# A change to a kernel

A Trainium2 kernel in raw Bass. Each change is traced through the code before it is run; then its result is given, and at the end why.

## The inputs

From the reference program:

~~~python
D_MODEL = 1024
BATCH = 1
SEQ = 256
DEPTH = 1
CTX_LEN = 256
GRID_W = 64
D_RNN = 1024
RNN_HEADS = 4
RNN_HEAD_DIM = D_RNN // RNN_HEADS
CONV_W = 4
LRU_C = 8.0
D_POOL = 1024
POOL_WINDOWS = (2, 4, 8, 16)
POOL_GROUP = D_POOL // len(POOL_WINDOWS)
IN_COLS = 2 * D_RNN + D_POOL + 2 * D_MODEL
N_EXPERTS = 32
TOP_K = 4
D_FF = 1024
SWIGLU_LIMIT = 7.0
SWIGLU_ALPHA = 1.702
EPS = 1e-6
kernel_name = 'hybrid_rglru_pool_moe_block'
_drawn_inputs = setup_inputs
def setup_inputs(seed: int = 0) -> dict:
    key = jax.random.key(seed)
    ks = iter(jax.random.split(key, 40))
    f32 = jnp.float32
    L = DEPTH
    def nrm(shape, scale):
        return jax.random.normal(next(ks), shape, f32) * scale
    def gain(shape):
        return 1.0 + 0.05 * jax.random.normal(next(ks), shape, f32)
    u = jax.random.uniform(next(ks), (L, 2, D_RNN), f32, minval=0.9, maxval=0.999)
    a0 = u ** (1.0 / LRU_C)
    lam = jnp.log(a0) - jnp.log1p(-a0)
    return {
        'x': nrm((BATCH, SEQ, D_MODEL), 1.0),
        'c': nrm((BATCH, D_MODEL), 1.0),
        'ctx': nrm((BATCH, CTX_LEN, D_MODEL), 1.0),
        'c_ctx': nrm((D_MODEL,), 1.0),
        'w_mod': nrm((L, D_MODEL, 6 * D_MODEL), 0.5 * D_MODEL ** -0.5),
        'b_mod': nrm((L, 6 * D_MODEL), 0.02),
        'norm_pre_mix': gain((L, D_MODEL)),
        'norm_post_mix': gain((L, D_MODEL)),
        'norm_pre_ffn': gain((L, D_MODEL)),
        'norm_post_ffn': gain((L, D_MODEL)),
        'w_in': nrm((L, D_MODEL, IN_COLS), D_MODEL ** -0.5),
        'conv_w': nrm((L, CONV_W, D_RNN), CONV_W ** -0.5),
        'conv_b': nrm((L, D_RNN), 0.02),
        'lru_wa': nrm((L, 2, RNN_HEADS, RNN_HEAD_DIM, RNN_HEAD_DIM), RNN_HEAD_DIM ** -0.5),
        'lru_ba': nrm((L, 2, D_RNN), 0.02),
        'lru_wx': nrm((L, 2, RNN_HEADS, RNN_HEAD_DIM, RNN_HEAD_DIM), RNN_HEAD_DIM ** -0.5),
        'lru_bx': nrm((L, 2, D_RNN), 0.02),
        'lru_lambda': lam,
        'pool_w': nrm((L, len(POOL_WINDOWS), POOL_GROUP, POOL_GROUP), POOL_GROUP ** -0.5),
        'pool_scale': 1.0 + 0.1 * jax.random.normal(next(ks), (L, D_POOL), f32),
        'w_rnn_proj': nrm((L, D_RNN, D_MODEL), D_RNN ** -0.5),
        'w_pool_proj': nrm((L, D_POOL, D_MODEL), D_POOL ** -0.5),
        'w_out': nrm((L, D_MODEL, D_MODEL), D_MODEL ** -0.5),
        'router_w': nrm((L, D_MODEL, N_EXPERTS), D_MODEL ** -0.5),
        'router_b': nrm((L, N_EXPERTS), 0.01),
        'exp_w1': nrm((L, N_EXPERTS, D_MODEL, 2 * D_FF), D_MODEL ** -0.5),
        'exp_b1': nrm((L, N_EXPERTS, 2 * D_FF), 0.02),
        'exp_w2': nrm((L, N_EXPERTS, D_FF, D_MODEL), D_FF ** -0.5),
        'exp_b2': nrm((L, N_EXPERTS, D_MODEL), 0.02),
    }
def setup_inputs(seed=0):
    import zlib
    import numpy as np
    out = dict(_drawn_inputs(seed))
    spreads = {}
    factors = {'norm_post_ffn': 4.13, 'lru_ba': 8.0, 'lru_bx': 8.0, 'exp_b1': 8.0, 'exp_b2': 8.0}
    for name, (base, spread) in spreads.items():
        noise = np.random.default_rng([zlib.crc32(name.encode()), seed]).standard_normal(out[name].shape)
        drawn = base * np.exp(spread * noise) if base else spread * noise
        out[name] = __import__('jax').numpy.asarray(drawn.astype(out[name].dtype))
    for name, factor in factors.items():
        out[name] = (out[name] * factor).astype(out[name].dtype)
    return out
~~~

## The kernel

This version passes the check below. Parts that the changes do not touch are left out, as marked.

~~~python
from contextlib import ExitStack
import numpy as np
import concourse.bass as bass
from concourse import mybir
F32 = mybir.dt.float32
I32 = mybir.dt.int32
U32 = mybir.dt.uint32
ALU = mybir.AluOpType
ACT = mybir.ActivationFunctionType
AX = mybir.AxisListType
ds = bass.ds
P = 128
D = 1024
KT = D // P
SEQ = 256
CTX = 256
TOK = CTX + SEQ
TT = SEQ // P
HEADS = 4
ROW = 64
ROWS = SEQ // ROW
PAD = 8
PROW = ROW + 2 * PAD
CONV = 4
E = 32
TOPK = 4
SLOTS = 64
MORE = 16
FILL = (3, 1, 2)
CPI = 6
FETCHED = 2
TWICE = 15
FOURS = [q for q in range(6, E - 2) if not TWICE <= q <= TWICE + 5]
NP = E + 1
FIXED = NP - 2
LAST = (E - 2) * CPI
ITEMS = NP + MORE
EPS = 1e-6
LIMIT = 7.0
ALPHA = 1.702
CHUNK = 256
CW = KT * CHUNK
BANK = 512
HALF = 512
NSLOT = 18
ACC, TMP, WIN, UT, XC, M2, ROWS_AT = 0, 2, 6, 8, 10, 16, 17
RING_SLOTS = [12, 13, 14, 15]
RING = len(RING_SLOTS)
MOD_SLOTS = [ACC, ACC + 1, TMP, TMP + 1, M2, ROWS_AT, TMP + 2, TMP + 3]
OUT_SLOTS = [XC, XC + 1, ACC, ACC + 1]
PAIRS = [UT, WIN, TMP + 2, TMP, ACC, M2, RING_SLOTS[2], RING_SLOTS[0], XC]
WSLOTS = len(PAIRS)
RING_CHUNKS = 4 + 2 * HEADS + 4 + 12 + 1 + 8
GM_SLOTS = [ROWS_AT, M2, XC, XC + 1]
GM_AT = [0, 1, 0, 1, 0, 1, 0, 2, 3, 0, 2, 3, 0, 2, 3, 0]
GM_EARLY = 7
# ... lines 57 to 59 left out
COL = {}
# ... lines 61 to 65 left out
NVEC = P + 64
# ... lines 67 to 80 left out
def build(nc, I, out):
    ctx = ExitStack()
    with ctx:
        def sb(name, shape, dt=F32):
            return ctx.enter_context(nc.sbuf_tensor(name, shape, dt))
        def sem(name):
            return ctx.enter_context(nc.semaphore(name))
        arena = sb("arena", [P, NSLOT * CW])
        def slot(n, w=CW):
            return arena[:, n * CW:n * CW + w]
        vtokb = sb("vtokb", [P, 2048])
# ... lines 92 to 94 left out
        RB = sb("RB", [P, 1408])
# ... lines 96 to 98 left out
        psum = [ctx.enter_context(nc.psum_tensor(f"bank{b}", [P, BANK], F32)) for b in range(8)]
# ... lines 100 to 115 left out
        b1r = sb("b1r", [P, HALF])
# ... lines 117 to 122 left out
        more = sb("more", [1, 1], I32)
# ... lines 124 to 143 left out
        row = {"g1": slot(ROWS_AT, D), "sc2": arena[:, ROWS_AT * CW + D:(ROWS_AT + 1) * CW], "sh2": b2buf[:, :], "g2": g2row[:, :]}
        ACC_ROWS = [("g1", "sh2"), ("sc2", "g2")]
        o = WIN * CW
        GP = 2 * ROWS * PROW
# ... lines 148 to 150 left out
        CP = CTX + CONV - 1
        xrp = RB[:, 0:4 * CP].rearrange("p (b s t) -> p b s t", b=2, s=2)
        def tmp(n):
            a = TMP * CW + n * 1024
            return arena[:, a:a + 1024].rearrange("p (j t) -> p j t", j=2)
# ... lines 156 to 160 left out
        w1_at = [w.rearrange("p (r n) -> p r n", r=2) for w in wpair]
        w2_at = [w.rearrange("p (r n) -> p r n", r=4) for w in wpair]
# ... lines 163 to 182 left out
        same = RB[0:MORE, 544:576]
# ... lines 184 to 193 left out
        actT = temps[:, 1024:1536].rearrange("p (h j c) -> p h j c", h=2, j=4)
# ... lines 195 to 198 left out
        bselq = bsel[:, :].rearrange("p (q c) -> p q c", q=4)
        ring_landed = [sem(f"ring_landed{r}") for r in range(RING)]
        expert_landed = [sem(f"expert_landed{n}") for n in range(WSLOTS)]
# ... lines 202 to 225 left out
        read_act, read_dve = sem("read_act"), sem("read_dve")
# ... lines 227 to 255 left out
        JOBS = len(read_at)
        TAIL_BANK = {("rk", 0): 6, ("vt", 2): 0, ("vt", 3): 1, ("lg", 1): 7, ("rk", 1): 6}
        BANK_AFTER = {("rk", 0): ("vt", 1), ("lg", 1): ("lg", 0), ("rk", 1): ("rk", 0)}
        def bank_of(kind, n):
            return psum[TAIL_BANK.get((kind, n), 4 + number[kind, n] % 4)]
        def read_of(kind, n):
            reader, count = read_at[number[kind, n]]
            return (read_act if reader == "A" else read_dve), count
        def cols(w, c):
            return w[:, c * CHUNK:(c + 1) * CHUNK].rearrange("(k p) n -> p k n", p=P)
        w_in, w_mod = I["w_in"][0], I["w_mod"][0]
        chunks, chunk_no = [], {}
        for kind, n, _ in plan:
            c = None
            if kind == "xr" and n < 2:
                c = [(w_in[n * HALF:(n + 1) * HALF, 0:HALF].rearrange("(k p) n -> p k n", p=P), 0)]
            elif kind == "xr" and n >= 4 and n % 2 == 0:
                c = [(cols(w_in, n // 2), 0)]
            elif kind == "lru":
                h, d = n // 2, n % 2
                c = [(I[w][0, d, h].rearrange("(k p) n -> p k n", p=P), q * 512)
                     for q, w in enumerate(("lru_wa", "lru_wx"))]
            elif kind in ("gg", "xp", "mr", "mp"):
                c = [(cols(w_in, {"gg": 4, "xp": 8, "mr": 12, "mp": 16}[kind] + n), 0)]
            elif kind == "pw" and n == 0:
                c = [(I["pool_w"][0].rearrange("g (k p) n -> p g k n", p=P), 0)]
            elif kind in ("rp", "pp"):
                c = [(cols(I[{"rp": "w_rnn_proj", "pp": "w_pool_proj"}[kind]][0], n), 0)]
            if c:
                chunk_no[kind, n] = len(chunks)
                chunks.append(c)
        landed, per = [], [0] * RING
# ... lines 288 to 290 left out
        def chunk_of(kind, n):
            return slot(RING_SLOTS[chunk_no[kind, n] % RING])
        def chunk_used(n):
            kind, m = next(key for key, c in chunk_no.items() if c == n)
            if kind == "lru":
                return gates_done, m + 1
            if kind == "xr" and m == 0:
                return rows_used, 1
            if kind == "xr" and m == 1:
                return job_done, number["xr", 3] + 1
            if kind in ("xr", "pw"):
                m += {"xr": 1, "pw": 3}[kind]
            return job_done, number[kind, m] + 1
        NF = len(chunks)
        assert NF == RING_CHUNKS
        assert [chunk_no["rp", c] % RING for c in range(4)] == [1, 2, 3, 0]
        def place_of(i):
            return i if i <= TWICE else i - 1
        def place_done(q):
            return q if q < TWICE else q + 1
        def load_no(i, c):
            return (place_of(i) if isinstance(i, int) else E - 2) * CPI + c
        def slot_of(i, c):
            return load_no(i, c) % WSLOTS
        def by_four(i):
            return isinstance(i, int) and place_of(i) in FOURS
        def is_double(q, c):
            s = (q * CPI + c) % WSLOTS
            return q in FOURS and c in (0, 2) and PAIRS[(s + 1) % WSLOTS] == PAIRS[s] - 2
        signals, counts = [], [0] * WSLOTS
        for n in range(E * CPI - CPI):
            if n % CPI and is_double(n // CPI, n % CPI - 1):
                signals.append(signals[-1])
            else:
                counts[n % WSLOTS] += 16
                signals.append((n % WSLOTS, counts[n % WSLOTS]))
        def landed_at(i, c):
            s, value = signals[load_no(i, c)]
            return expert_landed[s], value if isinstance(i, int) else i * 16 + (value - 16 * FIXED)
        def four_rows(e, c):
            return I["exp_w1"][0, ds(e, 1), c // 2 * 512:(c // 2 + 1) * 512, :].rearrange("a (p r) n -> p (a r) n", r=4)
        def expert_src(e, c):
            if c < 4:
                return I["exp_w1"][0, ds(e, 1), c * 256:(c + 1) * 256, :].rearrange("a (p r) n -> p (a r) n", r=2)
            return I["exp_w2"][0, ds(e, 1), (c - 4) * 512:(c - 3) * 512, :].rearrange("a (p r) n -> p (a r) n", r=4)
        def load_vectors(eng, names):
            for name, n in names:
                src = I[name]
                while len(src.shape) > 1:
                    src = src.rearrange({2: "a b -> (a b)", 3: "a b c -> (a b c)"}[len(src.shape)])
                src = src.rearrange("(r q) -> r q", q=P)
                c = COL[name]
                o = c // P * P
                eng.dma_start(vstage[c - o:c - o + n, o:o + P], src).then_inc(vecs_landed, 16)
        def xrows(src):
            return src.broadcast_to([P, src.shape[-1]])
        block = ctx.enter_context(nc.Block())
        @block.sync
        def _(sp):
            def load_expert(q, e, c):
                s = (q * CPI + c) % WSLOTS
                sp.dma_start((w1_at if c < 4 else w2_at)[s], expert_src(e, c)).then_inc(expert_landed[s], 16)
            def load_by_four(q, e, c):
                s = (q * CPI + c) % WSLOTS
                if c >= 4:
                    load_expert(q, e, c)
                elif is_double(q, c):
                    to = arena[:, (PAIRS[s] - 2) * CW:(PAIRS[s] + 2) * CW].rearrange("p (r n) -> p r n", r=4)
                    sp.dma_start(to, four_rows(e, c)).then_inc(expert_landed[s], 16)
                else:
                    r = 2 * (1 - c % 2)
                    sp.dma_start(w1_at[s], four_rows(e, c)[:, r:r + 2, :]).then_inc(expert_landed[s], 16)
            def load_last(e, c):
                s = ((E - 2) * CPI + c) % WSLOTS
                if c not in tail_half:
                    load_expert(E - 2, e, c)
                    return
                to, src = (w1_at if c < 4 else w2_at)[s], expert_src(e, c)
                m = to.shape[1] // 2
                sp.dma_start(to[:, 0:m, :], src[:, 0:m, :]).then_inc(tail_half[c], 16)
                sp.dma_start(to[:, m:2 * m, :], src[:, m:2 * m, :]).then_inc(expert_landed[s], 16)
            def load_refill(e, c):
                sp.wait_ge(half_used, 1)
                sp.dma_start(w1_at[0][:, 0:1, :], expert_src(e, c)[:, 0:1, :]).then_inc(half_landed, 16)
                sp.wait_ge(w_used, 1)
                sp.dma_start(w1_at[0][:, 1:2, :], expert_src(e, c)[:, 1:2, :]).then_inc(expert_landed[0], 16)
            def load_mod(g):
                for n in range(4):
                    r = slice(n * 256, (n + 1) * 256)
                    for w in range(2):
                        o = w * D + g * HALF
                        sp.dma_start(modw[2 * (2 * g + n // 2) + w][:, n % 2 * 2:n % 2 * 2 + 2, :],
                                     w_mod[r, o:o + HALF].rearrange("(k p) n -> p k n", p=P)).then_inc(mod_landed[4 * g + n], 16)
            for t in range(4):
                src = I["ctx" if t < 2 else "x"][0, t % 2 * P:(t % 2 + 1) * P, :]
                sp.dma_start(xin[:, t, :], src).then_inc(tokens_landed[t], 16)
            load_vectors(sp, (ROWS1 + ROWS2)[1::2])
            for n, parts in enumerate(chunks):
                if n < 2:
                    load_mod(n)
                if n >= RING:
                    sp.wait_ge(*chunk_used(n - RING))
                at = RING_SLOTS[n % RING] * CW
                for src, o in parts:
                    w = int(np.prod(src.shape)) // P
                    dst = arena[:, at + o:at + o + w]
                    if len(src.shape) == 4:
                        dst = dst.rearrange("p (g k n) -> p g k n", g=src.shape[1], k=src.shape[2])
# ... lines 399 to 401 left out
                if n == chunk_no["pp", 2]:
                    sp.wait_ge(job_done, number["mp", 3] + 1)
                    load_expert(0, 0, 0)
                if n == chunk_no["pp", 3]:
                    sp.wait_ge(job_done, number["pw", 3] + 1)
                    load_expert(0, 0, 1)
                if n == chunk_no["rp", 0]:
                    sp.wait_ge(job_done, number["rs", 5] + 1)
# ... lines 410 to 452 left out
            for t in range(TT):
                for half in range(2):
                    r = slice(half * HALF, (half + 1) * HALF)
                    sp.wait_ge(out_ready, 2 * t + half + 1)
                    sp.dma_start(out[0, t * P:(t + 1) * P, r], x1[:, t, r]).then_inc(out_written, 16)
            sp.wait_ge(out_written, 16 * 2 * TT)
        @block.gpsimd
        def _(pool):
            g = nc.gpsimd
            chain = [0]
            def link(ins):
                chain[0] += 1
                ins.then_inc(pool_chain, 1)
                pool.wait_ge(pool_chain, chain[0])
# ... lines 467 to 488 left out
            for n in range(16):
# ... lines 490 to 494 left out
                if q in GM_AT[:n]:
                    pool.wait_ge(gm_done, max(m for m in range(n) if GM_AT[m] == q) + 1)
                pool.dma_start(slot(GM_SLOTS[q]), w_mod[k * P:(k + 1) * P, (h + 1) * CW:(h + 2) * CW]).then_inc(gm_landed[q], 16)
            for g_row, c in (("g1", 2), ("sh2", 3), ("sc2", 4), ("g2", 5)):
                pool.dma_start(brow[g_row], xrows(I["b_mod"][0:1, c * D:(c + 1) * D])).then_inc(brow_landed, 16)
# ... lines 500 to 502 left out
            def bias_rows_of(e):
                one = unit[:, ds(e, 1), :].rearrange("p a q -> p q a").broadcast_to([P, 4, SLOTS])
                g.tensor_copy(bselq, one).then_inc(bsel_ready, 1)
            bias_rows_of(0)
            for i in range(FIXED):
# ... lines 508 to 515 left out
            with pool.Fori(FIXED, last_item) as i:
                pool.wait_ge(w_used, i * CPI + 1)
                bias_rows_of(pool.value_load(tabE[0:1, ds(i + 1, 1)], min_val=0, max_val=E - 1))
        @block.tensor
        def _(pe):
            mm = nc.tensor.matmul
            job = [0]
            def start_job(kind, n):
                m = job[0]
                if (kind, n) in TAIL_BANK:
                    if (kind, n) in BANK_AFTER:
                        pe.wait_ge(*read_of(*BANK_AFTER[kind, n]))
                    else:
                        pe.wait_ge(v_ready, 1)
                    return bank_of(kind, n)
                if m >= 4:
                    reader, count = read_at[m - 4]
                    pe.wait_ge(read_act if reader == "A" else read_dve, count)
                return psum[4 + m % 4]
            def end_job(ins):
                job[0] += 1
                ins.then_inc(job_done, 1)
            def arrive(kind, n):
                c = chunk_no[kind, n]
                pe.wait_ge(ring_landed[c % RING], landed[c])
                return chunk_of(kind, n)
            def wo(t, h, k0=0, k1=KT):
                for k in range(k0, k1):
                    last = mm(psum[2 * t + h][:, :], mgT[:, k, t * P:(t + 1) * P],
                              wo_w[k // 2][:, k % 2, h * HALF:(h + 1) * HALF], start=(k == 0), stop=(k == KT - 1))
                if k1 == KT:
                    last.then_inc(wo_done, 1)
            def fill(b, n, w=BANK):
                for _ in range(n):
                    mm(b[:, 0:w], ones[:, :], slotno[:, 0:w], start=True, stop=True)
            def first_bias():
                pe.wait_ge(late_landed, 16 * 6)
                pe.wait_ge(bsel_ready, 1)
                pe.wait_ge(*read_of("vt", 0))
                bank_read(4)
                bias_products()
            def bias_products():
                for q in range(4):
                    h = q % 2
                    r = slice(q * E, (q + 1) * E)
                    mm(psum[4 + q // 2][h * SLOTS:(h + 1) * SLOTS, :], bselq[r, q, :], b1r[r, :], start=True, stop=False)
            def bank_read(b):
                pe.wait_ge(*read_of(*max((key for key in number if bank_of(*key) is psum[b]), key=lambda key: number[key])))
            def mod_columns(g):
                for k in range(KT):
                    n = 2 * g + k // 4
                    if g == 0 and k == 6:
                        pe.wait_ge(consts_ready, 2)
                        fill(psum[3], 1, 256)
                    pe.wait_ge(mod_landed[4 * g + k // 2], 32)
                    for q in range(2):
                        for w in range(2):
                            c = 32 * (2 * q + w)
                            cols_q = modw[2 * n + w][:, k % 4, :].rearrange("p (j q n) -> p q j n", j=2, q=2)[:, q]
                            last = mm(psum[2 * g][c:c + 32, 0:256], sT[:, 32 * k:32 * k + 32], cols_q,
                                      start=(k == 0), stop=(k == KT - 1))
                    last.then_inc(mod_used, 1)
            def turn_mod(g):
                pe.wait_ge(modrow_ready, g + 1)
                for j in range(2):
                    last = nc.tensor.transpose(psum[2 * g + 1][:, j * P:(j + 1) * P], modrow[g][:, j * P:(j + 1) * P], ident[:, :])
                last.then_inc(mod_turned, 1)
            def xr_rows(j, k):
                pe.wait_ge(uT_act if k % 2 else uT_dve, k // 2 + 1)
                w = chunk_of("xr", k // 4).rearrange("p (k n) -> p k n", k=4)
                return mm(bank_of("xr", j)[:, :], w[:, k % 4, j * P:(j + 1) * P], uT[:, k, :], start=(k == 0), stop=(k == KT - 1))
            pe.wait_ge(consts_ready, 1)
            for kind, n, _ in plan:
                if kind == "lru":
# ... lines 590 to 597 left out
                    for q in range(2):
                        for j in range(2):
                            for k in range(2):
                                last = mm(psum[2 * q + j][:, :], w[:, q, k, j * P:(j + 1) * P],
                                          xc[:, 2 * h + k, :], start=(k == 0), stop=(k == 1))
                    last.then_inc(gates_done, 1)
                    continue
                if kind == "xt" and n % 2 == 0:
                    pe.wait_ge(tok_scaled, n // 2 + 1)
                if kind == "xr" and n == 0:
                    pe.wait_ge(silu_ready, 1)
                    mod_columns(0)
# ... lines 610 to 651 left out
                elif kind in ("xp", "gg", "mr", "mp", "rp", "pp"):
                    if kind == "rp" and n == 0:
                        pe.wait_ge(yrnn_ready, 1)
                    if kind == "rp" and n == 3:
                        pe.wait_ge(gates_read, 2 * HEADS)
                        pe.wait_ge(sh2_ready, 1)
                        mm(psum[3][:, 0:E], ones[:, :], sh2sum, start=True, stop=True).then_inc(rb_summed, 1)
                    if kind == "pp" and n == 0:
                        pe.wait_ge(read_act, read_at[number["pw", 3]][1])
# ... lines 661 to 717 left out
                elif kind == "rk":
# ... lines 719 to 722 left out
                    mm(psum[2][:, 0:E], ones[:, :], mask[:, 0, :], start=True, stop=False)
                    mm(psum[2][:, 0:E], ones[:, :], mask[:, 1, :], start=False, stop=True).then_inc(cnt_done, 1)
            def turn_weights():
                pe.wait_ge(comb_ready, 1)
                pe.wait_ge(*read_of("vt", 2))
                for t in range(TT):
                    last = nc.tensor.transpose(psum[0][0:E, t * P:(t + 1) * P], comb_v[:, t, :], ident[:, :])
                last.then_inc(ct_done, 1)
            def first_gather():
                pe.wait_ge(v_ready, TT)
                pe.wait_ge(sel_ready, 1)
                for q in range(2):
                    r = slice(q * 256, (q + 1) * 256)
                    if q:
                        pe.wait_ge(cnt_read, 1)
                    for t in range(TT):
                        for h in range(2):
                            last = mm(psum[3 - q][h * SLOTS:(h + 1) * SLOTS, r], sel[:, t, :],
                                      vtok[:, t, h * HALF + q * 256:h * HALF + (q + 1) * 256], start=(t == 0), stop=(t == TT - 1))
                    last.then_inc(gather_half, 1)
            def first_turn(q):
                pe.wait_ge(xgt_ready, q + 1)
                if q:
                    bank_read(7)
                for j in range(2 * q, 2 * q + 2):
                    last = nc.tensor.transpose(psum[1 + 6 * q][:, j * P:(j + 1) * P], xgt[:, q * 256 + j % 2:q * 256 + 256:2], ident[:, :])
                last.then_inc(xT_done, 1)
            def gather(n):
                pe.wait_ge(sel_ready, n + 1)
                b = psum[6]
                for t in range(TT):
                    for h in range(2):
                        last = mm(b[h * SLOTS:(h + 1) * SLOTS, :], sel[:, t, :], vtok[:, t, h * HALF:(h + 1) * HALF],
                                  start=(t == 0), stop=(t == TT - 1))
                last.then_inc(gather_done, 1)
            def turn_tokens(n):
                pe.wait_ge(xgt_ready, n + 2)
                b = psum[4]
                for j in range(4):
                    src = xgt[:, j:HALF:4] if by_four(n) else xgt[:, j // 2 * 256 + j % 2:j // 2 * 256 + 256:2]
                    last = nc.tensor.transpose(b[:, j * P:(j + 1) * P], src, ident[:, :])
                last.then_inc(xT_done, 1)
            def arrive_half(i, c):
                if not isinstance(i, int) and c in tail_half:
                    pe.wait_ge(tail_half[c], i * 16 + 16 * (1 - FIXED))
                elif isinstance(i, int) and load_no(i, c) == WSLOTS:
                    pe.wait_ge(half_landed, 16)
                else:
                    pe.wait_ge(*landed_at(i, c))
            def arrive_rest(i, c):
                if (not isinstance(i, int) and c in tail_half) or (isinstance(i, int) and load_no(i, c) == WSLOTS):
                    pe.wait_ge(*landed_at(i, c))
            def first_map(i, first=False):
                for c in range(4):
                    if first and c == 1:
                        turn_weights()
                        pe.wait_ge(xg_ready, 2)
                    s = slot_of(i, c)
                    arrive_half(i, c)
                    for r in range(2):
                        k = 2 * c + r
                        kx = 4 * (c // 2) + 2 * (1 - c % 2) + r if by_four(i) else k
                        if r:
                            arrive_rest(i, c)
                        for q in range(2):
                            for h in range(2):
                                o = q * D + h * HALF
                                last = mm(psum[4 + q][h * SLOTS:(h + 1) * SLOTS, :], xg[:, kx // 4, kx % 4, :],
                                          w1_at[s][:, r, o:o + HALF], start=False, stop=(k == KT - 1))
                        if first and k == 0:
                            last.then_inc(half_used, 1)
                    last.then_inc(w_used, 1)
            def second_map(i):
                for c in range(2):
                    s = slot_of(i, 4 + c)
                    arrive_half(i, 4 + c)
                    for r in range(4):
                        if r == 2:
                            arrive_rest(i, 4 + c)
                        for h in range(2):
                            last = mm(psum[6][h * SLOTS:(h + 1) * SLOTS, :], actT[:, c, r, :],
                                      w2_at[s][:, r, h * HALF:(h + 1) * HALF], start=(c == 0 and r == 0), stop=(c == 1 and r == 3))
                    last.then_inc(w_used, 1)
            def second_map_halves(i):
                for q in range(2):
                    for c in range(2):
                        s = slot_of(i, 4 + c)
                        if q == 0:
                            arrive_half(i, 4 + c)
                        for r in range(4):
                            if q == 0 and r == 2:
                                arrive_rest(i, 4 + c)
                            for h in range(2):
                                o = h * HALF + q * 256
                                last = mm(psum[6 + q][h * SLOTS:(h + 1) * SLOTS, 0:256], actT[:, c, r, :], w2_at[s][:, r, o:o + 256],
                                          start=(c == 0 and r == 0), stop=(c == 1 and r == 3))
                    last.then_inc(y_half, 1)
            def scatter_halves(n):
                pe.wait_ge(gt_ready, n + 1)
                for t in range(TT):
                    for q in range(2):
                        pe.wait_ge(y_ready, n + (1 + q))
                        for h in range(2):
                            r = slice(h * SLOTS, (h + 1) * SLOTS)
                            last = mm(psum[2 * t + h][:, q * 256:(q + 1) * 256], gt[r, t * P:(t + 1) * P], yS[r, q * 256:(q + 1) * 256],
                                      start=False, stop=False, skip_group_check=True)
                    last.then_inc(scatter_done, 1)
            def scatter(n):
                pe.wait_ge(gt_ready, n + 1)
                pe.wait_ge(y_ready, n + 1)
                for t in range(TT):
                    for h in range(2):
                        r = slice(h * SLOTS, (h + 1) * SLOTS)
                        last = mm(psum[2 * t + h][:, :], gt[r, t * P:(t + 1) * P], yS[r, :],
                                  start=False, stop=False, skip_group_check=True)
                    last.then_inc(scatter_done, 1)
            def turn_table():
                pe.wait_ge(table_ready, 1)
                bank_read(7)
                for q in range(2):
                    last = mm(psum[7][0:1, q * MORE:(q + 1) * MORE], tabf[:, q:q + 1], ident[0:MORE, 0:MORE],
                              start=True, stop=True)
                last.then_inc(table_done, 1)
            def sum_g2():
                pe.wait_ge(g2_part, 1)
                for h in range(2):
                    mm(psum[2 + h][:, :], ones[:, :], g2row[:, h * HALF:(h + 1) * HALF], start=True, stop=True).then_inc(g2_summed, 1)
            def bias_rows():
                pe.wait_ge(g2_ready, 2)
                pe.wait_ge(ct_read, 1)
                pe.wait_ge(cnt_read, 1)
                pe.wait_ge(b2_landed, 16)
                for t in range(TT):
                    for half in range(2):
                        mm(psum[2 * t + half][:, :], combT[:, t * P:(t + 1) * P], b2s[:, half * 512:(half + 1) * 512],
                           start=True, stop=False, skip_group_check=True)
            def item(i, first=False, last=False):
                pe.wait_ge(bsel_ready, i + 1)
                pe.wait_ge(xg_ready, 1 if first else i + 2)
                if not first:
                    pe.wait_ge(gt_ready, i)
                    bias_products()
                first_map(i, first)
                if first:
                    turn_table()
                    sum_g2()
                    bank_read(6)
                else:
                    if isinstance(i, int) and i == 1:
                        bias_rows()
                    scatter(i - 1)
                if last:
                    fill(psum[6], 1)
                else:
                    gather(i + 1)
                pe.wait_ge(act_ready, i + 1)
                if first:
                    pe.wait_ge(items_ready, 1)
                for j in range(4):
                    turned = nc.tensor.transpose(psum[7][:, j * P:(j + 1) * P], actf[:, j:HALF:4], ident[:, :])
                turned.then_inc(actT_done, 1)
                if not last:
# ... lines 885 to 899 left out
            first_turn(1)
            item(0, first=True)
            for i in range(1, FIXED):
                item(i)
            last_item = pe.value_load(more[0:1, 0:1], min_val=0, max_val=MORE - 1) + (NP - 1)
            with pe.Fori(FIXED, last_item) as i:
                item(i)
            item(last_item, last=True)
            scatter_halves(last_item)
        @block.scalar
        def _(act):
# ... lines 911 to 913 left out
            def link(ins):
                chain[0] += 1
                ins.then_inc(act_chain, 1)
                act.wait_ge(act_chain, chain[0])
            def job_of(kind, n):
                act.wait_ge(job_done, number[kind, n] + 1)
                return bank_of(kind, n)
# ... lines 921 to 950 left out
            for q in range(4):
                act.dma_start(b1r[q * E:(q + 1) * E, :], I["exp_b1"][0][:, q * HALF:(q + 1) * HALF]).then_inc(late_landed, 16)
            act.dma_start(rw[:, :].rearrange("p (k e) -> p k e", k=KT),
                          I["router_w"][0].rearrange("(k p) e -> p k e", p=P)).then_inc(late_landed, 16)
            act.dma_start(rb[:, :], I["router_b"].broadcast_to([P, E])).then_inc(late_landed, 16)
            act.wait_ge(consts_ready, 2)
            def take_xr(j):
                b = job_of("xr", j)
                if j >= 2:
                    act.wait_ge(conv_done, j - 1)
                a.activation(xrp[:, j % 2, :, 2:2 + CTX], b[:, :].rearrange("p (s t) -> p s t", s=2),
                             ACT.Copy).then_inc(read_act, 1)
# ... lines 963 to 1011 left out
            for n in range(6):
                b = job_of("rs", n)
                r = row[ACC_ROWS[n // 4][n % 4 // 2]]
                a.activation(r[:, n % 2 * HALF:(n % 2 + 1) * HALF], b[:, :], ACT.Copy).then_inc(read_act, 1)
            a.activation(stat[:, 16:18], ones[:, 0:2], ACT.Sqrt).then_inc(act_warm, 1)
            act.wait_ge(act_warm, 1)
# ... lines 1018 to 1021 left out
            def square_mix(t, h):
                act.wait_ge(wo_done, 2 * t + h + 1)
                a.activation(scratch[:, h * HALF:(h + 1) * HALF], psum[2 * t + h][:, :], ACT.Square, scale=0.5,
                             accum_out=small[:, 64 + 2 * t + h:65 + 2 * t + h]).then_inc(ssq2_ready, 1)
                act.wait_ge(ssq2_ready, 2 * t + h + 1)
            def roots(t):
                act.wait_ge(var2, t + 1)
                a.activation(stat[:, 16 + t:17 + t], stat[:, 14 + t:15 + t], ACT.Sqrt).then_inc(root2, 1)
                for h in range(2):
                    n = 2 * t + h
                    act.wait_ge(x1_ready, n + 1)
                    a.activation(scratch[:, h * HALF:(h + 1) * HALF], x1[:, t, h * HALF:(h + 1) * HALF], ACT.Square,
                                 accum_out=small[:, 68 + n:69 + n]).then_inc(ssq3_ready, 1)
                    act.wait_ge(ssq3_ready, n + 1)
                act.wait_ge(var3, t + 1)
                a.activation(stat[:, 24 + t:25 + t], stat[:, 22 + t:23 + t], ACT.Sqrt).then_inc(root3, 1)
            def take_turned(t):
                for q in range(2):
                    b = job_of("vt", 2 * t + q)
                    a.activation(vT[:, 4 * q:4 * q + 4, t * P:(t + 1) * P], b[:, :].rearrange("p (j t) -> p j t", j=4),
                                 ACT.Copy).then_inc(read_act, 1)
# ... lines 1043 to 1054 left out
            def take_first():
                for q in range(2):
                    r = slice(q * 256, (q + 1) * 256)
                    act.wait_ge(gather_half, q + 1)
                    a.activation(xgt[:, r], psum[3 - q][:, r], ACT.Copy).then_inc(xgt_ready, 1)
                for q in range(2):
                    act.wait_ge(xT_done, q + 1)
                    a.activation(xg[:, :, 2 * q:2 * q + 2, :], psum[1 + 6 * q][:, q * 256:(q + 1) * 256].rearrange(
                        "p (j h c) -> p h j c", j=2, h=2), ACT.Copy).then_inc(xg_ready, 1)
            def take_tokens(n):
                act.wait_ge(gather_done, n)
                b = psum[6]
                a.activation(xgt, b[:, :], ACT.Copy).then_inc(xgt_ready, 1)
                act.wait_ge(xT_done, n + 2)
                b = psum[4]
                a.activation(xg, b[:, :].rearrange("p (j h c) -> p h j c", j=4, h=2), ACT.Copy).then_inc(xg_ready, 1)
            def item(i, last=False):
                act.wait_ge(glu_ready, i + 1)
                a.activation(sg, glu, ACT.Sigmoid, scale=ALPHA).then_inc(sig_ready, 1)
                if isinstance(i, int) and i == 0:
                    for h in range(2):
                        act.wait_ge(g2_summed, h + 1)
                        a.activation(g2row[:, h * HALF:(h + 1) * HALF], psum[2 + h][:, :], ACT.Copy).then_inc(g2_ready, 1)
                if not last:
                    take_tokens(i + 1)
# ... lines 1080 to 1096 left out
            item(last_item, last=True)
            def square_out(t, half):
                act.wait_ge(scatter_done, last_item * 2 + (t + 1))
                if half == 0:
                    act.wait_ge(mout_ready, t + 1)
                n = 2 * half + t
                a.activation(glu, psum[2 * t + half][:, :], ACT.Square,
                             accum_out=small[:, 32 + n:33 + n]).then_inc(ssq4_ready, 1)
                act.wait_ge(ssq4_ready, 2 * t + (1 if half else 2))
            def root_out(t):
                act.wait_ge(var4, t + 1)
                a.activation(small[:, 40 + t:41 + t], small[:, 38 + t:39 + t], ACT.Sqrt).then_inc(root4, 1)
# ... lines 1109 to 1116 left out
        def _(dve):
            v = nc.vector
            chain = [0]
            def link(ins):
                chain[0] += 1
                ins.then_inc(dve_chain, 1)
                dve.wait_ge(dve_chain, chain[0])
            def job_of(kind, n):
                dve.wait_ge(job_done, number[kind, n] + 1)
                return bank_of(kind, n)
            def col(name, n=0, w=1):
                return vecT[:, COL[name] + n:COL[name] + n + w]
            def take_turned(n):
                t, q = n // 2, n % 2
                b = job_of("xt", n)
                v.tensor_copy(uT[:, 4 * q:4 * q + 4, t * P:(t + 1) * P], b[:, :].rearrange("p (j t) -> p j t", j=4)).then_inc(read_dve, 1)
# ... lines 1133 to 1147 left out
            L = lambda n: lamw[:, 16 * n:16 * n + 16]
# ... lines 1149 to 1197 left out
            def conv(j):
                dve.wait_ge(read_act, read_at[number["xr", j]][1])
                o = xc[:, j, :].rearrange("p (s t) -> p s t", s=2)
                x = xrp[:, j % 2]
                link(v.tensor_scalar(o, x[:, :, 0:CTX], col("conv_w", j), col("conv_b", j), ALU.mult, ALU.add))
                for w in range(1, CONV):
                    ins = v.scalar_tensor_tensor(o, x[:, :, w:w + CTX], col("conv_w", w * KT + j), o,
                                                 ALU.mult, ALU.add)
                    if w < CONV - 1:
                        link(ins)
                ins.then_inc(conv_done, 1)
            def mod_product(n):
                k, h, q = n // 2, n % 2, GM_AT[n]
                dve.wait_ge(gm_landed[q], 16 * GM_AT[:n + 1].count(q))
                w, s_k = slot(GM_SLOTS[q]), sT[:, 32 * k:32 * k + 1]
                if k == 0:
                    v.tensor_scalar(acc[h], w, s_k, None, ALU.mult).then_inc(gm_done, 1)
                else:
                    dve.wait_ge(gm_done, n - 1)
                    v.scalar_tensor_tensor(acc[h], w, s_k, acc[h], ALU.mult, ALU.add).then_inc(gm_done, 1)
# ... lines 1218 to 1318 left out
            def one_hot(e, r):
                for t in range(TT):
                    ins = v.tensor_scalar(sel[:, t, :], slotno[:, ds(r * 128, SLOTS)], rank[:, ds(e + t * E, 1)], None,
                                          ALU.is_equal)
                ins.then_inc(sel_ready, 1)
            def weighted(e, r):
                for t in range(TT):
                    ins = v.tensor_scalar(selw[:, t, :], slotno[:, ds(r * 128, 128)], rank[:, ds(e + t * E, 1)],
                                          comb[:, ds(e + t * E, 1)], ALU.is_equal, ALU.mult)
                ins.then_inc(selw_ready, 1)
            ib = ecol[:, 0:E].rearrange("p (k e) -> p k e", k=1).broadcast_to([P, TOPK, E])
            def mix_half(t, h):
                dve.wait_ge(ssq2_ready, 2 * t + h + 1)
                r = slice(h * HALF, (h + 1) * HALF)
                return v.tensor_tensor(mG[:, t, r], psum[2 * t + h][:, :], row["g1"][:, r], ALU.mult)
# ... lines 1334 to 1372 left out
            def take_rank(t):
                b = job_of("rk", t)
                dve.wait_ge(mask_ready, t + 1)
                ins = v.scalar_tensor_tensor(rank_v[:, t, :], b[:, 0:E], 1.0, mask[:, t, :], ALU.add, ALU.mult)
                ins.then_inc(read_dve, 1)
                dve.wait_ge(*((read_dve, read_at[number["rk", t]][1])))
# ... lines 1379 to 1440 left out
            STEPS = 2
            def item(i, last=False):
                def step(ins, n):
                    ins.then_inc(dve_chain, 1)
                    dve.wait_ge(dve_chain, i * STEPS + (base + n))
# ... lines 1446 to 1465 left out
                dve.wait_ge(actT_done, i + 1)
                v.tensor_copy(actT, psum[7][:, :].rearrange("p (j h c) -> p h j c", j=4, h=2)).then_inc(actT_ready, 1)
                if not last:
                    dve.wait_ge(spread_done, i + 1)
# ... lines 1470 to 1478 left out
            def then(ins):
                tail[0] += 1
                ins.then_inc(tail_chain, 1)
                dve.wait_ge(tail_chain, tail[0])
            def mout_half(t, half):
                if half:
                    dve.wait_ge(ssq4_ready, 2 * t + 1)
                else:
                    dve.wait_ge(scatter_done, last_item * 2 + (t + 1))
                r = slice(half * HALF, (half + 1) * HALF)
                return v.tensor_tensor(mout[:, t, r], psum[2 * t + half][:, :], row["g2"][:, r], ALU.mult)
            def variance(t):
                dve.wait_ge(ssq4_ready, 2 * t + 2)
                then(v.tensor_tensor(small[:, 36 + t:37 + t], small[:, 32 + t:33 + t], small[:, 34 + t:35 + t], ALU.add))
                v.tensor_scalar(small[:, 38 + t:39 + t], small[:, 36 + t:37 + t], 1.0 / D, EPS, ALU.mult, ALU.add).then_inc(var4, 1)
            def output(t):
                dve.wait_ge(root4, t + 1)
                then(v.reciprocal(small[:, 42 + t:43 + t], small[:, 40 + t:41 + t]))
                for half in range(2):
                    r = slice(half * HALF, (half + 1) * HALF)
                    v.scalar_tensor_tensor(x1[:, t, r], mout[:, t, r], small[:, 42 + t:43 + t], x1[:, t, r],
                                           ALU.mult, ALU.add).then_inc(out_ready, 1)
# ... lines 1501 to 1510 left out
_INS = ["x", "c", "ctx", "c_ctx", "w_mod", "b_mod", "norm_pre_mix", "norm_post_mix", "norm_pre_ffn",
# ... lines 1512 to 1514 left out
def kernel(**inputs):
# ... lines 1516 to 1519 left out
    for name in _INS:
        a = np.ascontiguousarray(inputs[name])
        arrays[f"in_{name}"] = a
        aps[name] = nc.dram_tensor(f"in_{name}", a.shape, mybir.dt.from_np(a.dtype), kind="ExternalInput").ap()
    out = nc.dram_tensor("out", (1, SEQ, D), F32, kind="ExternalOutput").ap()
# ... lines 1525 to 1528 left out
~~~

## The check

Each version is built for the chip and then run in the instruction-level simulator with its race detector on. The run must end, and the outputs must be finite and agree with the reference within bounds. A version can fail by a data race, a semaphore race, a deadlock, NaN or inf, wrong values, a read of memory that it has not written, or a refusal by the build. The simulator fills memory that was never written with NaN and refuses most reads of bytes that still belong to an earlier tile.

## Change 1, to the kernel above

~~~diff
--- before.py
+++ after.py
@@ -316,7 +316,7 @@
             return isinstance(i, int) and place_of(i) in FOURS
         def is_double(q, c):
             s = (q * CPI + c) % WSLOTS
-            return q in FOURS and c in (0, 2) and PAIRS[(s + 1) % WSLOTS] == PAIRS[s] - 2
+            return q in FOURS and c in (0, 2, 4) and PAIRS[(s + 1) % WSLOTS] == PAIRS[s] - 2
         signals, counts = [], [0] * WSLOTS
         for n in range(E * CPI - CPI):
             if n % CPI and is_double(n // CPI, n % CPI - 1):
@@ -329,10 +329,12 @@
             return expert_landed[s], value if isinstance(i, int) else i * 16 + (value - 16 * FIXED)
         def four_rows(e, c):
             return I["exp_w1"][0, ds(e, 1), c // 2 * 512:(c // 2 + 1) * 512, :].rearrange("a (p r) n -> p (a r) n", r=4)
+        def eight_rows(e):
+            return I["exp_w2"][0, ds(e, 1), :, :].rearrange("a (p r) n -> p (a r) n", r=8)
         def expert_src(e, c):
             if c < 4:
                 return I["exp_w1"][0, ds(e, 1), c * 256:(c + 1) * 256, :].rearrange("a (p r) n -> p (a r) n", r=2)
-            return I["exp_w2"][0, ds(e, 1), (c - 4) * 512:(c - 3) * 512, :].rearrange("a (p r) n -> p (a r) n", r=4)
+            return eight_rows(e)[:, 4 * (5 - c):4 * (6 - c), :]
         def load_vectors(eng, names):
             for name, n in names:
                 src = I[name]
@@ -352,11 +354,11 @@
                 sp.dma_start((w1_at if c < 4 else w2_at)[s], expert_src(e, c)).then_inc(expert_landed[s], 16)
             def load_by_four(q, e, c):
                 s = (q * CPI + c) % WSLOTS
-                if c >= 4:
+                if is_double(q, c):
+                    to = arena[:, (PAIRS[s] - 2) * CW:(PAIRS[s] + 2) * CW].rearrange("p (r n) -> p r n", r=4 if c < 4 else 8)
+                    sp.dma_start(to, four_rows(e, c) if c < 4 else eight_rows(e)).then_inc(expert_landed[s], 16)
+                elif c >= 4:
                     load_expert(q, e, c)
-                elif is_double(q, c):
-                    to = arena[:, (PAIRS[s] - 2) * CW:(PAIRS[s] + 2) * CW].rearrange("p (r n) -> p r n", r=4)
-                    sp.dma_start(to, four_rows(e, c)).then_inc(expert_landed[s], 16)
                 else:
                     r = 2 * (1 - c % 2)
                     sp.dma_start(w1_at[s], four_rows(e, c)[:, r:r + 2, :]).then_inc(expert_landed[s], 16)
@@ -555,10 +557,14 @@
                 bank_read(4)
                 bias_products()
             def bias_products():
-                for q in range(4):
-                    h = q % 2
-                    r = slice(q * E, (q + 1) * E)
-                    mm(psum[4 + q // 2][h * SLOTS:(h + 1) * SLOTS, :], bselq[r, q, :], b1r[r, :], start=True, stop=False)
+                for half in range(2):
+                    for q in range(2):
+                        for h in range(2):
+                            m = 2 * q + half
+                            r = slice(m * E, (m + 1) * E)
+                            rows = b1r[r, :].rearrange("e (m h n) -> e h m n", h=2, n=4)[:, h]
+                            mm(psum[4 + q][h * SLOTS:(h + 1) * SLOTS, half * 256:(half + 1) * 256], bselq[r, m, :], rows,
+                               start=True, stop=False)
             def bank_read(b):
                 pe.wait_ge(*read_of(*max((key for key in number if bank_of(*key) is psum[b]), key=lambda key: number[key])))
             def mod_columns(g):
@@ -786,9 +792,9 @@
                             arrive_rest(i, c)
                         for q in range(2):
                             for h in range(2):
-                                o = q * D + h * HALF
+                                w = w1_at[s][:, r, q * D:(q + 1) * D].rearrange("p (m h n) -> p h m n", h=2, n=4)[:, h]
                                 last = mm(psum[4 + q][h * SLOTS:(h + 1) * SLOTS, :], xg[:, kx // 4, kx % 4, :],
-                                          w1_at[s][:, r, o:o + HALF], start=False, stop=(k == KT - 1))
+                                          w, start=False, stop=(k == KT - 1))
                         if first and k == 0:
                             last.then_inc(half_used, 1)
                     last.then_inc(w_used, 1)
@@ -800,7 +806,7 @@
                         if r == 2:
                             arrive_rest(i, 4 + c)
                         for h in range(2):
-                            last = mm(psum[6][h * SLOTS:(h + 1) * SLOTS, :], actT[:, c, r, :],
+                            last = mm(psum[6][h * SLOTS:(h + 1) * SLOTS, :], actT[:, 1 - c, r, :],
                                       w2_at[s][:, r, h * HALF:(h + 1) * HALF], start=(c == 0 and r == 0), stop=(c == 1 and r == 3))
                     last.then_inc(w_used, 1)
             def second_map_halves(i):
@@ -814,7 +820,7 @@
                                 arrive_rest(i, 4 + c)
                             for h in range(2):
                                 o = h * HALF + q * 256
-                                last = mm(psum[6 + q][h * SLOTS:(h + 1) * SLOTS, 0:256], actT[:, c, r, :], w2_at[s][:, r, o:o + 256],
+                                last = mm(psum[6 + q][h * SLOTS:(h + 1) * SLOTS, 0:256], actT[:, 1 - c, r, :], w2_at[s][:, r, o:o + 256],
                                           start=(c == 0 and r == 0), stop=(c == 1 and r == 3))
                     last.then_inc(y_half, 1)
             def scatter_halves(n):
~~~

### Trace

1. The diff, hunk by hunk.
- `is_double`: chunk 4 may become a double load; touches `signals`, `counts`, `expert_landed`.
- `eight_rows`, `expert_src`: partition p now holds `exp_w2` rows 8p..8p+7; chunk 4 takes r 4..7, chunk 5 takes r 0..3.
- `load_by_four`: the double test comes first; a chunk-4 double fills four arena slots with r=8.
- `bias_products`: eight matmuls of 256 columns replace four of 512; banks 4 and 5, `b1r`, `bselq`, all `start=True`.
- `first_map`: the moving operand becomes a strided [128,128,4] view of `w1_at[s]`; `start=False` stays.
- `second_map`, `second_map_halves`: `actT[:, c]` becomes `actT[:, 1 - c]`.

2. Which chunk-4 loads become double? PAIRS = [8,6,4,2,0,16,14,12,10]. `PAIRS[(s+1)%9] == PAIRS[s]-2` holds except at s=4 (0 then 16); at s=8 it is 10 then 8, true. For c=4, s=(6q+4)%9 cycles 4,1,7 for q%3 = 0,1,2. So q=6 stays single, q=7 (s=1) and q=8 (s=7) are double. The earlier doubles use s=0,6,3 for c=0 and s=2,8,5 for c=2.

3. Layout of the double. For q=7: `to` covers slots 4..7, 4·2048 = 8192 floats, r=8 gives n=1024, which matches `eight_rows` [128,8,1024]. Rows 0..3 land at slots 4,5, which is PAIRS[2], the pair of c=5. Rows 4..7 land at slots 6,7, the pair of c=4. This assumes `wpair[s]` starts at PAIRS[s], as the w1 double implies; its definition is not printed. `expert_src(e,4)` gives `4*(5-4):4*(6-4)` = 4:8 and c=5 gives 0:4, so single and double loads agree.

4. Semaphore counts. `signals` appends `signals[-1]` when `is_double(n // CPI, n % CPI - 1)`, so for q=7, n=47 reuses the entry of n=46 on `expert_landed[1]`, and `counts[2]` is not raised. `landed_at` reads `signals`, so TensorE follows. FOURS ends at q=29, FIXED=31, so the register loop uses q=30 with single loads. The SP loop that skips the second chunk of a double and waits on `w_used` before overwriting both pairs lies in lines 410 to 452 and is left out; it is not judged here.

5. Feature mapping. In `first_map`, `"p (m h n) -> p h m n"` with h=2, n=4 gives m=128 and feature f = 8m+4h+n. Output column 4m+n on partitions h·64..h·64+63 holds that feature. The transpose reads `actf[:, j:HALF:4]`, columns 4m+j, so output partition m, free index (h,c), holds feature 8m+4h+j. The copy stores `actT[p,h,j,c]`. Chunk c=0 holds w2 rows 8p+4+r and needs h=1 = 1−c; c=1 holds 8p+r and needs h=0. The `1 - c` index is right in both second maps.

6. Bias values. `b1r[m*E:(m+1)*E]` holds `exp_b1[:, m*512:(m+1)*512]`. With m = 2q+half this is features half·512.. of part q. The view `"e (m h n) -> e h m n"` has inner m=64, [32,64,4], 256 columns; local feature 8m'+4h+n goes to column half·256+4m'+n = 4(64·half+m')+n. That agrees with step 5. `bselq[r, m, :]` and `rows` both start at partition 32m, as before with q. Both are written earlier under `late_landed` and `bsel_ready`. The values placed are correct.

7. Do the bias values survive into the accumulation? Issue order, all `start=True`:
- half 0: bank 4 partitions 0..63, bank 4 64..127, bank 5 0..63, bank 5 64..127, columns 0..255.
- half 1: the same four regions, columns 256..511.
The Trainium skill, "PSUM — Partial Sum Buffer", states that a first matmul clears the written-bits over the whole 2 KiB bank on the quadrants it writes, whichever columns it addresses, and that a later matmul without that flag overwrites where the bit is clear. The half-1 matmul on bank 4, partitions 0..63, clears quadrants 0 and 1 across columns 0..511 and sets bits only on 256..511. The bias in columns 0..255 remains as data with the bit clear. The same happens in the other three regions. In the old code each `start=True` wrote a full 512 columns of its own quadrants, so no group cleared another.

8. Follow it into `first_map`. At k=0, `mm(psum[4 + q][h * SLOTS:(h + 1) * SLOTS, :], ..., start=False, stop=(k == KT - 1))` writes all 512 columns. On 256..511 it adds to the bias; on 0..255 it overwrites. Columns 0..255 are m=0..63, features 0..511 of both parts. Half of the first-layer biases vanish, in `first_bias` and in every later `item`. `exp_b1` has scale 0.02·8 = 0.16 against pre-activations near unit size, and the branch is multiplied by a gain near 4.13. The error is finite, since overwriting leaves no unwritten bytes, and large enough to expect a miss of the bounds. The same page says such a clearing raises no error on the chip. Whether the builder checks groups here (other matmuls carry `skip_group_check=True`, these do not) is not shown, so a build refusal remains possible but unproven.

9. Row tiles in one bank. Partition rows per matmul: half 0 uses rows 0..31 (bank 4) and 64..95 (bank 5); half 1 uses rows 32..63 (bank 4) and 96..127 (bank 5). Bank 4, quadrants 0 and 1, is now written by row tile 0 (instruction 1) and row tile 32 (instruction 5), with no wait between them. The same skill page warns that two TensorE writes from different row tiles into one bank × quadrant collide when concurrent. The old loop put row tiles 0 and 32 into bank 4 on different quadrants only. Between instructions 1 and 5 stand three matmuls; instruction 2 (row tile 0, bank 4, partitions 64..127) and instruction 6 (row tile 32, same region) are likewise four apart. The loop order with `half` outermost spaces them, but no semaphore orders them. The Trainium skill, "TensorE: Matmul & The Clock Gate", has matmuls of distinct row groups starting a few nanoseconds apart, so overlap of 2 and 5 or 6 is not excluded. A bank-conflict report is possible, and would come at `first_bias`, before outputs are compared.

10. Neighbours and waits. No wait was removed. The calls keep `bank_read(4)` and `pe.wait_ge(gt_ready, i)` in front. The strided operands step in elements within a partition row (8 and 1), which is legal. SBUF and PSUM use is unchanged.

11. Weighing. The layouts, indices and printed counts hold. The lost bias in columns 0..255 of banks 4 and 5 is certain on every schedule, and the simulator follows the written-bits. The row-tile conflict is possible and would be met earlier, as would a builder check on groups, but neither is certain from the printed lines. The forecast is a run that ends with finite values outside the bounds.

Verdict before the run: it gives wrong values (chance of passing: 7 in 100).

### Result

The version failed with a data race.

~~~text
PsumBankConflict: PSUM bank conflict (core 0): PE WRITE(bank4) and the earlier PE WRITE(bank4) both use PSUM bank 4, partitions 0-31, and nothing orders them: the earlier instruction is PE instruction #689 and engine PE is only synchronized with PE instructions through #685. PSUM collision: two Tensor Engine matmuls from different row tiles (stationary operands at SBUF partitions 0 and 32, tiling mode 32x64) write the same PSUM bank quadrant (partitions 0-63 and 0-63) without ordering. The PE array runs different row tiles of one tiling mode concurrently; on trn2 this is NRT error 1004 (PSUM_COLLISION) at 4 or more fp32 columns per matmul and silently wrong sums at 1-2 columns.
Prior Instruction I-2772 :  PE Matmult wait:S[read_act]>=40 out=[dt.float32@bank4_set:[[512, 64], [1, 256]]] in=[dt.float32@b1r_set:[[512, 32], [8, 64], [1, 4]], dt.float32@bsel_set:[[256, 32], [1, 64]]] start_tensor_calc=True stop_tensor_calc=False tile_size=(32, 64) tile_position=(0, 0) 
Current Instruction I-2776 :  PE Matmult out=[dt.float32@bank4_set+256:[[512, 64], [1, 256]]] in=[dt.float32@b1r_set+16384:[[512, 32], [8, 64], [1, 4]], dt.float32@bsel_set+8256:[[256, 32], [1, 64]]] start_tensor_calc=True stop_tensor_calc=False tile_size=(32, 64) tile_position=(32, 0) 
~~~

## Trying a fix

Step 9 found it: on bank4, I-2772 (b1r_set, tile_position (0, 0)) and I-2776 (b1r_set+16384, tile_position (32, 0)) are its instructions 1 and 5. Packing each part's h columns into one b1r block cures this and step 7's clearing; ordering alone would leave the latter.

~~~diff
--- before.py
+++ after.py
@@ -558,12 +558,8 @@
                 bias_products()
             def bias_products():
-                for half in range(2):
-                    for q in range(2):
-                        for h in range(2):
-                            m = 2 * q + half
-                            r = slice(m * E, (m + 1) * E)
-                            rows = b1r[r, :].rearrange("e (m h n) -> e h m n", h=2, n=4)[:, h]
-                            mm(psum[4 + q][h * SLOTS:(h + 1) * SLOTS, half * 256:(half + 1) * 256], bselq[r, m, :], rows,
-                               start=True, stop=False)
+                for q in range(4):
+                    h = q % 2
+                    r = slice(q * E, (q + 1) * E)
+                    mm(psum[4 + q // 2][h * SLOTS:(h + 1) * SLOTS, :], bselq[r, q, :], b1r[r, :], start=True, stop=False)
             def bank_read(b):
                 pe.wait_ge(*read_of(*max((key for key in number if bank_of(*key) is psum[b]), key=lambda key: number[key])))
@@ -956,5 +952,6 @@
                     ins.then_inc(uT_act, 1)
             for q in range(4):
-                act.dma_start(b1r[q * E:(q + 1) * E, :], I["exp_b1"][0][:, q * HALF:(q + 1) * HALF]).then_inc(late_landed, 16)
+                b1_src = I["exp_b1"][0][:, q // 2 * D:(q // 2 + 1) * D].rearrange("e (m h n) -> e h m n", h=2, n=4)[:, q % 2]
+                act.dma_start(b1r[q * E:(q + 1) * E, :].rearrange("e (m n) -> e m n", n=4), b1_src).then_inc(late_landed, 16)
             act.dma_start(rw[:, :].rearrange("p (k e) -> p k e", k=KT),
                           I["router_w"][0].rearrange("(k p) e -> p k e", p=P)).then_inc(late_landed, 16)
~~~

Each bank half on the 64-partition groups again gets one 512-column starting matmul from one row tile, so nothing collides or clears a neighbour. Block 2*part+h holds features 8m+4h+n at column 4m+n, as first_map expects. Four DMAs still raise late_landed to 16 * 6. New risks are the [32, 128, 4] DMA views and a second fault in the left-out loader of the double chunk 4; both look modest. Chance of passing: 83 in 100.

The patched version passed the check.

The pass confirms that the packed b1r blocks give one row tile per bank quadrant and right values; the patched version was not run on a chip. The patch cures the fault. The double load stays; the eight 256-column bias matmuls go, and the bias loads now take runs of four elements. The code that calls `load_by_four` is left out, so that its waits suit a double chunk 4 rests on the pass alone. "Four DMAs still raise late_landed to 16 * 6" is false: they give 16 * 4, the two router loads the rest.

## Why change 1 failed

The Trainium skill, "PSUM — Partial Sum Buffer", gives the deciding rule: different row tiles of one tiling mode may not write one bank quadrant unordered, and disjoint columns do not help. Before the change `h = q % 2` sent the two row tiles of each bank to different quadrants. At 256 columns a chip would raise status 1004 when the two writes overlap.

The trace in hindsight. Step 9 found the exact pair and noted that no semaphore orders it, yet concluded "A bank-conflict report is possible". Step 11 then ranked it below the lost bias: "neither is certain from the printed lines". This assumed that a report needs actual overlap in time. The check counts two accesses that nothing orders, and the loop holds no wait, so the conflict was certain and is met in `first_bias`, before any comparison of outputs. Being four instructions apart orders nothing across row tiles. Step 9's "overlap of 2 and 5 or 6" also names a harmless pair: instructions 2 and 5 write different quadrants, while 2 and 6, 3 and 7, and 4 and 8 conflict as 1 and 5 do.

Steps 5 and 6, on the feature mapping and bias values, hold. The second fault, of steps 7 and 8, follows the PSUM page, but the failing run stopped before it could show, and no run tested it alone. The patched version lacks it: each starting matmul writes all 512 columns of its own quadrants, so none clears the bits of another. Step 8's possible builder refusal did not occur.

To carry over. When a change alters which operand partitions feed small-K matmuls, list row tile, bank and quadrant for each one; two row tiles of one tiling mode writing one bank quadrant, where no wait or explicit drain puts the later write after the completion of the earlier, is a certain conflict in this check, whatever the columns and even a few instructions apart. It ranks ahead of a fault that shows only at the final comparison.
